# A change to a kernel

A Trainium2 kernel in Tile for eight cores. Each change is traced through the code before it is run; then its result is given, and at the end why.

## The inputs

From the reference program:

~~~python
D_MODEL = 1024
BATCH = 1
SEQ = 256
DEPTH = 2
GRID_W = 64
CTX_LEN = 256
HEAD_DIM = 64
ROPE_FREQS = HEAD_DIM // 4
ROPE_THETA = 10000.0
Q_BLOCK = 128
EPS = 1e-6
ATTN_SCALE = HEAD_DIM ** -0.5
FOURIER_GROUP_DIM = 64
FOURIER_GROUPS = (3 * D_MODEL // 8) // FOURIER_GROUP_DIM
FOURIER_WIDTH = FOURIER_GROUPS * FOURIER_GROUP_DIM
DIFF_HEADS = D_MODEL // 256
DIFF_QK_WIDTH = DIFF_HEADS * 2 * HEAD_DIM
DIFF_V_DIM = 2 * HEAD_DIM
DIFF_V_WIDTH = DIFF_HEADS * DIFF_V_DIM
GQA_Q_HEADS = D_MODEL // 128
GQA_GROUP = 4
GQA_KV_HEADS = GQA_Q_HEADS // GQA_GROUP
GQA_Q_WIDTH = GQA_Q_HEADS * HEAD_DIM
GQA_KV_WIDTH = GQA_KV_HEADS * HEAD_DIM
CONV_WIDTH = 3 * D_MODEL // 8
CONV_KERNEL = 31
N_BRANCHES = 4
D_FF = 4 * D_MODEL
N_MOD = 6
KV_SIZES = (DIFF_QK_WIDTH, DIFF_V_WIDTH, GQA_KV_WIDTH, GQA_KV_WIDTH)
REST_SIZES = (FOURIER_WIDTH, DIFF_QK_WIDTH, GQA_Q_WIDTH, 2 * CONV_WIDTH, N_BRANCHES * D_MODEL)
KV_COLS = sum(KV_SIZES)
IN_COLS = KV_COLS + sum(REST_SIZES)
~~~

The reference program's inputs, by name, type and shape, before any split over the cores:

~~~text
x: bfloat16 [1, 256, 1024]
c: bfloat16 [1, 1024]
ctx: bfloat16 [1, 256, 1024]
c_ctx: bfloat16 [1024]
w_mod: bfloat16 [2, 1024, 6144]
b_mod: bfloat16 [2, 6144]
g_pre_mix: bfloat16 [2, 1024]
g_post_mix: bfloat16 [2, 1024]
g_pre_mlp: bfloat16 [2, 1024]
g_post_mlp: bfloat16 [2, 1024]
w_in: bfloat16 [2, 1024, 7552]
q_norm: bfloat16 [2, 64]
k_norm: bfloat16 [2, 64]
diff_lambda: bfloat16 [2, 4, 64]
diff_subln: bfloat16 [2, 128]
conv_dw: bfloat16 [2, 31, 384]
conv_dw_bias: bfloat16 [2, 384]
conv_ln_g: bfloat16 [2, 384]
conv_ln_b: bfloat16 [2, 384]
w_br_fourier: bfloat16 [2, 384, 1024]
w_br_diff: bfloat16 [2, 512, 1024]
w_br_gqa: bfloat16 [2, 512, 1024]
w_br_conv: bfloat16 [2, 384, 1024]
w_out: bfloat16 [2, 1024, 1024]
w_ff1: bfloat16 [2, 1024, 4096]
w_ff2: bfloat16 [2, 4096, 1024]
~~~

## The kernel

This version passes the check below. Parts that the changes do not touch are left out, as marked.

~~~python
import contextlib
import math
import numpy as np
import ml_dtypes
from concourse import mybir
import concourse.bass as bass
BF = mybir.dt.bfloat16
H = mybir.dt.float16
F32 = mybir.dt.float32
A = mybir.ActivationFunctionType
ALU = mybir.AluOpType
AX = mybir.AxisListType
G8 = [list(range(8))]
# ... lines 14 to 61 left out
def kernel(tc, ins, outs):
# ... lines 63 to 70 left out
    def dep(frm, to, sync=False):
        tc.add_manual_dep(
            frm.ins, to.ins.name,
            mybir.DependencyInfo(mybir.DependencyClass.Sync if sync else mybir.DependencyClass.NoSync, mybir.DependencyReason.DATA),
            reason="order",
        )
    with tc.tile_pool(name="w", bufs=1) as wp, tc.tile_pool(name="act", bufs=1) as ap_, \
            tc.tile_pool(name="tmp", bufs=2) as tp, tc.tile_pool(name="sm", bufs=4) as sp, \
            tc.tile_pool(name="psA", bufs=4, space=bass.MemoryType.PSUM) as psA, \
            tc.tile_pool(name="psB", bufs=2, space=bass.MemoryType.PSUM) as psB, \
            tc.tile_pool(name="psC", bufs=2, space=bass.MemoryType.PSUM) as psC, contextlib.ExitStack() as ctx_:
        last_mm = {}
        ctx_.enter_context(tc.manual_schedule(engines={mybir.EngineType.PE}))
        def group(key, ps, pairs):
            n = len(pairs)
            first = last = None
            for i, (l, r) in enumerate(pairs):
                last = nc.tensor.matmul(ps, l, r, start=(i == 0), stop=(i == n - 1))
                if first is None:
                    first = last
            if key is not None:
                if key in last_mm:
                    dep(first, last_mm[key])
                last_mm[key] = last
            return last
        uid = [0]
        def U(s):
            uid[0] += 1
            return f"{s}_{uid[0]}"
        def bankA(dt=F32, n=512):
            return psA.tile([128, n], dt, name=U("psA"), tag="A")
        def bankB(dt=F32, n=512):
            return psB.tile([128, n], dt, name=U("psB"), tag="B")
        def bankC(dt=F32, n=512):
            return psC.tile([128, n], dt, name=U("psC"), tag="C")
        eps_t = ap_.tile([128, 1], F32, name="eps_t")
        nc.vector.memset(eps_t[:], EPS)
        epsf = ap_.tile([128, 1], F32, name="epsf")
        nc.vector.memset(epsf[:], EPS / 256)
        one_t = ap_.tile([128, 1], F32, name="one_t")
        nc.vector.memset(one_t[:], 1.0)
        st1 = ap_.tile([128, 128], BF, name="st1")
        st2 = ap_.tile([128, 128], BF, name="st2")
        st3 = ap_.tile([128, 128], BF, name="st3")
# ... lines 115 to 117 left out
        cc_raw = ap_.tile([128, 2], BF, name="cc_raw")
        nc.sync.dma_start(out=cc_raw[:, 0:1], in_=ins["c"][0].rearrange("(p o) -> p o", o=1))
        nc.sync.dma_start(out=cc_raw[:, 1:2], in_=ins["c_ctx"][:].rearrange("(p o) -> p o", o=1))
        wm = [None, None]
        def load_wm(l, eng, split):
            t = wp.tile([128, 6144], BF, name=f"wm{l}", tag="wm")
            wm[l] = t
            r = []
            for a, b in split:
                r.append(eng.dma_start(out=t[:, a:b], in_=ins["w_mod"][l][:, a:b]))
            return r
        wmt = wp.tile([128, 6144], BF, name="wm0", tag="wm")
        wm[0] = wmt
        nc.sync.dma_start(out=wmt[:, 0:2048], in_=ins["w_mod"][0][:, 0:2048])
        xin = {}
        xin_all = wp.tile([128, 4, 1024], BF, name="xin_all", tag="w2")
        for s in ("x", "ctx"):
            for i in range(2):
                t = xin_all[:, len(xin), :]
                nc.sync.dma_start(out=t, in_=ins[s][0, i * 128:(i + 1) * 128, :])
                xin[s, i] = t
        identb = ap_.tile([128, 128], BF, name="identb")
        nc.scalar.dma_start(out=identb[:], in_=idb_d[:, :])
        nc.scalar.dma_start(out=st1[0:96, :], in_=ins["b_mod"].rearrange("l (c p) -> (l c) p", p=128))
        nc.scalar.dma_start(out=st1[96:112, :], in_=ins["g_pre_mix"].rearrange("l (c p) -> (l c) p", p=128))
        cb = ap_.tile([128, 4, 128], H, name="cb")
        nc.scalar.dma_start(out=cb[:], in_=cb_d[:, :].rearrange("p (a b) -> p a b", a=4))
        ident, rotP, blk, ones = [cb[:, i, :] for i in range(4)]
        for l in range(2):
            nc.gpsimd.dma_start(out=st3[64 + 32 * l:64 + 32 * l + 31, 0:48], in_=ins["conv_dw"][l])
            nc.gpsimd.dma_start(out=st3[64 + 32 * l:64 + 32 * l + 30, 64:112], in_=ins["conv_dw"][l, 1:31, :])
        nc.gpsimd.dma_start(out=st2[48:50, 0:64], in_=ins["q_norm"][:, :])
        nc.gpsimd.dma_start(out=st2[48:50, 64:128], in_=ins["k_norm"][:, :])
# ... lines 151 to 154 left out
        own = ap_.tile([64, 1024], BF, name="own")
        lvt = ap_.tile([128, 2, 4, 64], BF, name="lvt")
        def late_params():
            def ld(out, in_):
                dep(nc.gpsimd.dma_start(out=out, in_=in_), gate[0])
            ld(st2[52:54, 0:48], ins["conv_dw_bias"][:, :])
            ld(st2[54:56, 0:48], ins["conv_ln_g"][:, :])
            ld(st2[56:58, 0:48], ins["conv_ln_b"][:, :])
            ld(st2[50:52, :], ins["diff_subln"][:, :])
            ld(st2[0:16, :], ins["g_post_mix"].rearrange("l (c p) -> (l c) p", p=128))
            ld(st2[16:32, :], ins["g_pre_mlp"].rearrange("l (c p) -> (l c) p", p=128))
            ld(st2[32:48, :], ins["g_post_mlp"].rearrange("l (c p) -> (l c) p", p=128))
            ld(lvt[:].rearrange("p l a d -> p (l a d)"), ins["diff_lambda"].rearrange("l a d -> (l a d)").partition_broadcast(128))
            ld(own[0:32, :], ins["x"][0, bass.ds(pid * 32, 32), :])
            ld(own[32:64, :], ins["ctx"][0, bass.ds(pid * 32, 32), :])
        W = {}
        chain = []
# ... lines 172 to 184 stand in the diff
            def ld(name, offs, width, total):
                t = wp.tile([128, 8, total], BF, name=f"{name}{l}", tag=name)
                W[name, l] = t
                for dst, o in offs:
                    eng.dma_start(out=t[:, :, dst:dst + width], in_=wi[:, bass.ds(o, width)].rearrange("(k p) f -> p k f", p=128))
                return t
            t3 = wp.tile([128, 8, 112], BF, name=f"wc{l}", tag="wc")
            W["wc", l] = t3
            nc.gpsimd.memset(t3[:, :, 48:64], 0.0)
            eng.dma_start(out=t3[:, :, 0:48], in_=wi[:, bass.ds(2688 + pid * 48, 48)].rearrange("(k p) f -> p k f", p=128))
            eng.dma_start(out=t3[:, :, 64:112], in_=wi[:, bass.ds(3072 + pid * 48, 48)].rearrange("(k p) f -> p k f", p=128))
# ... lines 196 to 198 left out
            t = wp.tile([128, 8, 256], BF, name=f"wtok{l}", tag="wtok")
            W["wtok", l] = t
# ... lines 201 to 203 left out
            t2 = wp.tile([128, 8, 128], BF, name=f"wg{l}", tag="wg")
            W["wg", l] = t2
# ... lines 206 to 208 left out
        def load_wgt(l, eng):
            wi = ins["w_in"][l]
            t4 = wp.tile([128, 8, 4, 128], BF, name=f"wgt{l}", tag="wgt")
            W["wgt", l] = t4
            for b in range(4):
                eng.dma_start(out=t4[:, :, b, :], in_=wi[:, bass.ds(3456 + b * 1024 + pid * 128, 128)].rearrange("(k p) f -> p k f", p=128))
        def load_br(l, eng):
            t = wp.tile([128, 4, 128], BF, name=f"wbd{l}", tag="wbd")
            W["wbd", l] = t
            eng.dma_start(out=t[:], in_=ins["w_br_diff"][l].rearrange("(k p) f -> p k f", p=128))
            t = wp.tile([128, 8, 128], BF, name=f"wbgf{l}", tag="wbgf")
            W["wbgf", l] = t
            eng.dma_start(out=t[0:64, :, :], in_=ins["w_br_gqa"][l].rearrange("(k p) f -> p k f", p=64))
            eng.dma_start(out=t[64:128, 0:6, :], in_=ins["w_br_fourier"][l].rearrange("(k p) f -> p k f", p=64))
            t = wp.tile([48, 8, 128], BF, name=f"wbc{l}", tag="wbc")
            W["wbc", l] = t
            eng.dma_start(out=t[:], in_=ins["w_br_conv"][l].rearrange("(k p) f -> p k f", p=48))
            t = wp.tile([128, 1024], BF, name=f"wo{l}", tag="wo")
            W["wo", l] = t
            eng.dma_start(out=t[:], in_=ins["w_out"][l])
        def load_ff(l, eng):
            t = wp.tile([128, 8, 512], BF, name=f"w1{l}", tag="w1")
            W["w1", l] = t
            eng.dma_start(out=t[:], in_=ins["w_ff1"][l].rearrange("(k p) f -> p k f", p=128))
            t = wp.tile([128, 4, 1024], BF, name=f"w2{l}", tag="w2")
            W["w2", l] = t
            eng.dma_start(out=t[:], in_=ins["w_ff2"][l].rearrange("(k p) f -> p k f", p=128))
        def gather(src, dst, pattern, stream, xns=3500):
            with tc.collective(replica_groups=G8, shared_outs=[dst], sems=1, stream=stream) as cc:
                (recv,) = cc.sems
# ... lines 239 to 249 stand in the diff
        nc.vector.tensor_scalar(cm[:], cc_raw[:], -40.0, None, op0=ALU.max)
        nc.scalar.activation(ce[:], cm[:], A.Exp, scale=-1.0)
        nc.vector.tensor_scalar(ce[:], ce[:], 1.0, None, op0=ALU.add)
        nc.vector.reciprocal(ce[:], ce[:])
        nc.vector.tensor_tensor(csil[:], ce[:], cc_raw[:], op=ALU.mult)
        mods = [ap_.tile([128, 48, 2], F32, name=f"mods{l}") for l in range(2)]
        def mod_part(l, c0, c1, stream):
            n = c1 - c0
            ps = bankC()
            for c in range(c0, c1):
                nc.tensor.matmul(ps[:, 2 * (c - c0):2 * (c - c0) + 2], wm[l][:, c * 128:(c + 1) * 128], csil[:], start=True, stop=True)
            src = ap_.tile([128, 2 * n], F32, name=U("msrc"))
            nc.vector.tensor_copy(src[:], ps[:, 0:2 * n])
            dst = ap_.tile([128, 8, 2 * n], F32, name=U("mdst"))
            trig = gather(src[:], dst[:], "R p f -> S p R f", stream, 5000)
            def fin():
                red = ap_.tile([128, 2 * n], F32, name=U("mred"))
                nc.vector.reduce_sum(red[:], dst[:].rearrange("p r f -> p f r"), axis=AX.X)
                nc.vector.tensor_tensor(mods[l][:, c0:c1, :], red[:].rearrange("p (c s) -> p c s", s=2), bmod[l][:, c0:c1].unsqueeze(2).to_broadcast([128, n, 2]), op=ALU.add)
            return trig, fin
        SH1, G1, GX1, SH2, G2, GX2 = {}, {}, {}, {}, {}, {}
        SI = {"x": 0, "ctx": 1}
        def mod_first(l):
            for s in ("x", "ctx"):
                si = SI[s]
                SH1[l, s] = mods[l][:, 0:8, si]
                t = ap_.tile([128, 8], F32, name=f"G1{l}{s}")
                nc.vector.scalar_tensor_tensor(t[:], mods[l][:, 8:16, si], 1.0, gpm[l], op0=ALU.add, op1=ALU.mult)
                G1[l, s] = t[:]
        def mod_rest(l, streams=("x", "ctx")):
            for s in streams:
                si = SI[s]
                t = ap_.tile([128, 8], F32, name=f"GX1{l}{s}")
                nc.vector.tensor_tensor(t[:], mods[l][:, 16:24, si], gpo[l], op=ALU.mult)
                GX1[l, s] = t[:]
                SH2[l, s] = mods[l][:, 24:32, si]
                t = ap_.tile([128, 8], F32, name=f"G2{l}{s}")
                nc.vector.scalar_tensor_tensor(t[:], mods[l][:, 32:40, si], 1.0, gpl[l], op0=ALU.add, op1=ALU.mult)
                G2[l, s] = t[:]
                t = ap_.tile([128, 8], F32, name=f"GX2{l}{s}")
                nc.vector.tensor_tensor(t[:], mods[l][:, 40:48, si], gpol[l], op=ALU.mult)
                GX2[l, s] = t[:]
# ... lines 292 to 294 left out
        def to_cols(st, pv):
            ps = bankC(BF, 128)
            nc.tensor.transpose(ps[:], st[:], identb[:])
            nc.vector.tensor_copy(pv[:], ps[:])
        bmod = [pv1[:, 48 * l:48 * l + 48] for l in range(2)]
        gpm = [pv1[:, 96 + 8 * l:104 + 8 * l] for l in range(2)]
        mod_trig, mod_fin = mod_part(0, 0, 16, "m")
        gate.append(mod_trig)
        late_params()
        to_cols(st1, pv1)
# ... lines 305 to 320 stand in the diff
                nc.scalar.activation(junk[:], xin[s, i], A.Square, accum_out=ssq[:, j:j + 1])
            jj = slice(2 * si, 2 * si + 2)
            nc.scalar.activation(rst[:, jj], ssq[:, jj], A.Ln, scale=1.0 / 1024, bias=eps_t[:])
            nc.scalar.activation(rst[:, jj], rst[:, jj], A.Exp, scale=-0.5)
            rhi = tp.tile([128, 2], H, name=U("rhi"), tag="rhi")
# ... lines 326 to 344 stand in the diff
                o = t[:, c, :]
                i_ = xnT[s][:, c, :]
                if c % 2 == 0:
# ... lines 348 to 353 stand in the diff
        ENG.dma_start(out=cs256[:], in_=cs256_d[:, :].rearrange("(k p) f -> p k f", p=128))
        ENG.dma_start(out=cs64[:], in_=cs64_d[:, :])
        xres = {}
        lam_init = [0.8 - 0.6 * math.exp(-0.3 * l) for l in range(2)]
        gpo = [pv2[:, 8 * l:8 * l + 8] for l in range(2)]
        gpl = [pv2[:, 16 + 8 * l:24 + 8 * l] for l in range(2)]
        gpol = [pv2[:, 32 + 8 * l:40 + 8 * l] for l in range(2)]
        qkn = [pv2[:, 48 + l:49 + l] for l in range(2)]
        dwb = [pv2[0:48, 52 + l:53 + l] for l in range(2)]
        lng = [pv2[0:48, 54 + l:55 + l] for l in range(2)]
# ... lines 364 to 368 left out
        def conv_weights(l):
            if l == 0:
                to_cols(st3, pv3)
            t = cdg[l]
            base = 64 + 32 * l
            for p0 in (0, 64):
                nc.vector.tensor_tensor(t[p0:p0 + 48, :, :], ident[p0:p0 + 48, p0:p0 + 48].unsqueeze(1).to_broadcast([48, 16, 48]),
                                        pv3[p0:p0 + 48, base:base + 32].rearrange("p (i two) -> p i two", two=2)[:, :, 0].unsqueeze(2).to_broadcast([48, 16, 48]), op=ALU.mult)
        def more_params():
            to_cols(st2, pv2)
            for l in range(2):
                t = ap_.tile([128, 1], F32, name=f"subl{l}")
                nc.vector.tensor_scalar(t[:], pv2[:, 50 + l:51 + l], 1.0 - lam_init[l], None, op0=ALU.mult)
                subl.append(t)
                t = ap_.tile([48, 1], F32, name=f"dwb16{l}")
                nc.vector.tensor_scalar(t[:], dwb[l], 1.0 / 16, None, op0=ALU.mult)
                dwb16.append(t[:])
        def lambdas():
# ... lines 387 to 392 left out
            nc.scalar.activation(le[:], ls[:], A.Exp)
            for l in range(2):
                t = ap_.tile([128, 1], F32, name=f"nlam{l}")
                nc.vector.tensor_tensor(t[:], le[:, 2 * l + 1:2 * l + 2], le[:, 2 * l:2 * l + 1], op=ALU.subtract)
                nc.vector.tensor_scalar(t[:], t[:], -lam_init[l], None, op0=ALU.add)
                nlam.append(t)
        def residual():
            pso = bankC(BF, 512)
            for c in range(8):
                nc.tensor.transpose(pso[:, c * 64:(c + 1) * 64], own[:, c * 128:(c + 1) * 128], identb[0:64, 0:64])
            pov = pso[:].rearrange("p (c s t) -> p c s t", c=8, s=2)
            for si, s in enumerate(("x", "ctx")):
                t = ap_.tile([128, 8, 32], F32, name=f"xres0{s}")
                nc.vector.tensor_copy(t[:], pov[:, :, si, :])
                xres[s] = t
        def sigmoid_from(out, in_, shape, scale=1.0, tagp="sg"):
            m = tp.tile(shape, F32, name=U("sgm"), tag=tagp + "m", bufs=2 if tagp == "gt" else 1)
            nc.vector.tensor_scalar(m[:], in_, -40.0, None, op0=ALU.max)
            nc.scalar.activation(m[:], m[:], A.Exp, scale=-1.0)
            nc.scalar.activation(m[:], m[:], A.Ln, bias=one_t[0:shape[0], :])
            nc.scalar.activation(out, m[:], A.Exp, scale=-1.0)
        KV = {}
        def rhs(l, s, c):
            return hT[l, s][:, c, :]
        def kv_tiles(l):
            dk = ap_.tile([128, 512], H, name=f"dk{l}", tag="dk", bufs=2)
            gk = ap_.tile([64, 512], H, name=f"gk{l}", tag="gk", bufs=2)
            v = ap_.tile([128, 4, 192], H, name=f"v{l}", tag="v", bufs=2)
# ... lines 421 to 427 stand in the diff
            group(None, ps[:, 0:256], [(W["wdk", l][:, c, :], rhs(l, s, c)) for c in range(8)])
            if s == "ctx":
                nc.scalar.activation(dk[:, 256:512], ps[:, 0:256], A.Copy)
                return
            kb = tp.tile([128, 256], H, name=U("kb"), tag="kb")
            nc.scalar.activation(kb[:], ps[:, 0:256], A.Copy)
            T_["dk", l] = (ps, kb)
        def p_dk2(l):
            ps, kb = T_["dk", l]
            dk = KV[l][0]
            ps2 = bankC()
            nc.tensor.matmul(ps2[:, 0:256], rotP, kb[:], start=True, stop=True)
            t1 = tp.tile([128, 256], F32, name=U("t1"), tag="t1")
            nc.vector.tensor_tensor(t1[:], ps[:, 0:256], rope[:, 0, :], op=ALU.mult)
            t2 = tp.tile([128, 256], F32, name=U("t2"), tag="t2")
            nc.vector.tensor_tensor(t2[:], ps2[:, 0:256], rope[:, 1, :], op=ALU.mult)
            nc.vector.tensor_tensor(dk[:, 0:256], t1[:], t2[:], op=ALU.add)
        def p_tok(l, s, kvonly=False):
# ... lines 446 to 448 left out
            ps = bankA()
            pv = ps[:].rearrange("p (i f) -> p i f", i=2)
            key = U("tok")
            for i in range(2):
                group(key, pv[:, i, 0:nw], [(hT[l, s][:, c, i * 128:(i + 1) * 128], W["wtok", l][:, c, 0:nw]) for c in range(8)])
# ... lines 454 to 458 left out
        def p_wg(l, s):
            ps = bankA()
            qk = ps[:, 0:256]
            group(None, qk, [(W["wg", l][:, c, :], rhs(l, s, c)) for c in range(8)])
            sq = tp.tile([128, 256], H, name=U("gsq"), tag="gsq")
            nc.scalar.activation(sq[:], qk, A.Square, scale=1.0 / 16)
            a = None
            if s == "x":
                a = tp.tile([128, 256], H, name=U("ga"), tag="ga")
                nc.scalar.activation(a[:], qk, A.Identity, scale=qkn[l], bias=0.0)
            T_["wg", l, s] = (ps, sq, a)
        def p_wg2(l, s, kvonly=False):
            ps, sq, a = T_["wg", l, s]
# ... lines 472 to 474 left out
            nc.tensor.matmul(ps3[:, 0:256], blk, sq[:], start=True, stop=True)
            r = tp.tile([128, 256], F32, name=U("gr"), tag="gr")
            nc.scalar.activation(r[:], ps3[:, 0:256], A.Ln, scale=256.0 / 64, bias=eps_t[:])
            nc.scalar.activation(r[:], r[:], A.Exp, scale=-0.5)
# ... lines 479 to 481 left out
            if s == "ctx":
# ... lines 483 to 485 left out
            else:
# ... lines 487 to 492 left out
                nc.vector.tensor_tensor(t1[:], t1[:], t2[:], op=ALU.add)
# ... lines 494 to 496 left out
        def p_dq(l, s):
            hq = tp.tile([128, 8, 128], H, name=U("hq"), tag="hq", bufs=1)
            nc.vector.tensor_copy(hq[:], hT[l, s][:, :, bass.ds(half * 128, 128)])
            ps = bankA()
            group(None, ps[:, 0:128], [(W["wdq", l][:, c, :], hq[:, c, :]) for c in range(8)])
            if s == "ctx":
                dq = tp.tile([128, 128], H, name=U("dq"), tag="dq")
                nc.scalar.activation(dq[:], ps[:, 0:128], A.Copy)
                T_["dq", l, s] = dq
            else:
                qb = tp.tile([128, 128], H, name=U("qb"), tag="qb")
                nc.scalar.activation(qb[:], ps[:, 0:128], A.Copy)
                T_["dqp", l] = (ps, qb)
        def p_dq2(l):
            ps, qb = T_["dqp", l]
            dq = tp.tile([128, 128], H, name=U("dq"), tag="dq")
            ps2 = bankC()
            nc.tensor.matmul(ps2[:, 0:128], rotP, qb[:], start=True, stop=True)
            t1 = tp.tile([128, 128], F32, name=U("q1"), tag="t1")
            nc.vector.tensor_tensor(t1[:], ps[:, 0:128], ropeh[:, 0, :], op=ALU.mult)
            t2 = tp.tile([128, 128], F32, name=U("q2"), tag="t2")
            nc.vector.tensor_tensor(t2[:], ps2[:, 0:128], ropeh[:, 1, :], op=ALU.mult)
            nc.vector.tensor_tensor(dq[:], t1[:], t2[:], op=ALU.add)
            T_["dq", l, "x"] = dq
        YC = {}
        def c_glu(l, s):
            ps = bankA()
            g = ps[0:112, 0:256]
            group(None, g, [(W["wc", l][:, c, :], rhs(l, s, c)) for c in range(8)])
            sg = tp.tile([48, 256], F32, name=U("cvs"), tag="cvs", bufs=1)
            sigmoid_from(sg[:], ps[64:112, 0:256], [48, 256], tagp="cv")
            vv = tp.tile([112, 288], H, name=U("vv"), tag="vv")
            nc.gpsimd.memset(vv[:], 0.0)
            nc.vector.tensor_tensor(vv[0:48, 15:271], ps[0:48, 0:256], sg[:], op=ALU.mult)
            nc.vector.tensor_tensor(vv[64:112, 14:270], ps[0:48, 0:256], sg[:], op=ALU.mult)
            T_["vv", l, s] = vv
        def c_taps(l, s):
            vv = T_["vv", l, s]
            pc = bankA()
            y = pc[0:48, 0:256]
            group(None, y, [(cdg[l][:, i, :], vv[:, 2 * i:2 * i + 256]) for i in range(16)])
            yb = tp.tile([48, 256], H, name=U("yb"), tag="yb")
            nc.scalar.activation(yb[:], y, A.Identity, bias=dwb[l])
            ysq = tp.tile([48, 256], H, name=U("ysq"), tag="ysq")
            nc.scalar.activation(ysq[:], y, A.Square, scale=1.0 / 16, bias=dwb16[l])
            T_["yb", l, s] = (yb, ysq)
        def c_stat(l, s):
            yb, ysq = T_["yb", l, s]
            pst = bankC()
            for i in range(2):
                nc.tensor.matmul(pst[:, 2 * i:2 * i + 1], yb[:, i * 128:(i + 1) * 128], ones[0:48, 0:1], start=True, stop=True)
                nc.tensor.matmul(pst[:, 2 * i + 1:2 * i + 2], ysq[:, i * 128:(i + 1) * 128], ones[0:48, 0:1], start=True, stop=True)
            st = tp.tile([128, 4], F32, name=U("cst"), tag="cst")
            nc.vector.tensor_copy(st[:], pst[:, 0:4])
            std = tp.tile([128, 8, 4], F32, name=U("cstd"), tag="cstd")
            gather(st[:], std[:], "R p f -> S p R f", "c" + s, 6000)
            T_["std", l, s] = std
        def c_ln(l, s):
# ... lines 555 to 572 left out
        def c_out(l, s):
            abf, abl = T_["abf", l, s]
            yb = T_["yb", l, s][0]
            pb = bankC()
            key = U("cb")
# ... lines 578 to 589 left out
            dst = tp.tile([48, 8, 256], H, name=U("ycd"), tag="ycd")
# ... lines 591 to 598 left out
        def f_a(l, s):
            u = U_F[l, s]
            ps = bankA()
            group(None, ps[0:64, :], [(u[:, i, :], cs256[:, i, :]) for i in range(2)])
            a = tp.tile([64, 512], H, name=U("fa"), tag="fa")
            nc.scalar.activation(a[:], ps[0:64, :], A.Copy)
            T_["fa", l, s] = a
        def f_b(l, s):
            a = T_["fa", l, s]
            y1 = y1_tile(l, s)
            ps2 = bankC()
            group(None, ps2[64:128, 0:256], [(cs64[:, 64 * i:64 * i + 64], a[:, 256 * i:256 * i + 256]) for i in range(2)])
            nc.scalar.activation(y1[64:128, 128:384], ps2[64:128, 0:256], A.Copy)
# ... lines 612 to 656 left out
        def a_gt(l, s):
            nk = keys_of(s)[1]
            nt = nk // 128
            pT = tp.tile([128, 4, 256], H, name=U("pT"), tag="pT", bufs=1)
            for i in range(2):
                p = T_["pT", l, s][i]
                pt = bankC(H, 512)
                for t in range(nt):
                    nc.tensor.transpose(pt[:, t * 128:(t + 1) * 128], p[:, t * 128:(t + 1) * 128], ident)
# ... lines 666 to 669 left out
                else:
                    nc.scalar.activation(o, i_, A.Copy)
            T_["gT", l, s] = pT
        def a_dv(l, s):
# ... lines 674 to 676 left out
            po = bankB()
            o = po[:, 0:128]
            group(None, o, [(v[:, t0 + t, 0:128], aT[:, t * 128:(t + 1) * 128]) for t in range(nk // 128)])
            osq = tp.tile([128, 128], BF, name=U("osq"), tag="osq")
            nc.scalar.activation(osq[:], o, A.Square)
            T_["do", l, s] = (o, osq)
        def a_gv(l, s):
# ... lines 684 to 687 left out
            po = bankB()
            group(None, po[0:64, 0:256], [(v[:, t0 + t, 128:192], pT[:, t, :]) for t in range(nk // 128)])
            nc.scalar.activation(y1[0:64, 128:384], po[0:64, 0:256], A.Copy)
        def a_dn(l, s):
# ... lines 692 to 696 left out
            nc.scalar.activation(rr[:], pn[:, 0:128], A.Ln, scale=1.0 / 128, bias=eps_t[:])
            nc.scalar.activation(rr[:], rr[:], A.Exp, scale=-0.5)
            nc.vector.scalar_tensor_tensor(y1[:, 0:128], o, subl[l][:], rr[:], op0=ALU.mult, op1=ALU.mult)
            dst = tp.tile([128, 8, 384], H, name=U("y1d"), tag="y1d")
            gather(y1[:], dst[:], "R p f -> S p R f", s, 6000)
            YS[l, s] = dst
        SG = {}
        def gates(l, s, h):
            if h == 0:
                SG[l, s] = tp.tile([128, 4, 256], H, name=U("sgt"), tag="sgt")
            sg = SG[l, s]
            b0 = 2 * h
            ps = bankA()
            key = U("gt")
            for b in range(2):
                group(key, ps[:, b * 256:(b + 1) * 256], [(W["wgt", l][:, c, b0 + b, :], rhs(l, s, c)) for c in range(8)])
            sigmoid_from(sg[:, b0:b0 + 2, :].rearrange("p b t -> p (b t)"), ps[:], [128, 512], tagp="gt")
        def m_att(l, s):
            d = YS[l, s]
            z1 = bankA()
            z2 = bankA()
            k1, k2 = U("z"), U("z")
            gf = W["wbgf", l]
# ... lines 720 to 724 left out
            group(k1, z1[:, 256:512], [(W["wbd", l][:, h, :], d[:, 2 * h:2 * h + 2, 0:128]) for h in range(4)])
            m1 = tp.tile([128, 512], H, name=U("m1"), tag="m1")
            nc.vector.tensor_tensor(m1[:], z1[:], SG[l, s][:, 0:2, :].rearrange("p b t -> p (b t)"), op=ALU.mult)
            T_["m", l, s] = (z2, k2, m1)
        def m_conv(l, s):
            z2, k2, m1 = T_["m", l, s]
            yc = YC[l, s]
            group(k2, z2[:, 256:512], [(W["wbc", l][:, r, :], yc[:, r, :]) for r in range(8)])
            m2 = tp.tile([128, 512], H, name=U("m2"), tag="m2", bufs=1)
            nc.vector.tensor_tensor(m2[:], z2[:], SG[l, s][:, 2:4, :].rearrange("p b t -> p (b t)"), op=ALU.mult)
            nc.vector.tensor_tensor(m1[:], m1[:], m2[:], op=ALU.add)
# ... lines 736 to 823 stand in the diff
        p_dq(0, X)
        c_taps(0, X)
        p_wg2(0, X)
        c_glu(0, C)
        p_dq2(0)
        c_stat(0, X)
        p_dk(0, C)
        p_tok(0, C)
        p_wg(0, C)
        lambdas()
# ... lines 834 to 911 stand in the diff
        p_tok(1, C, True)
        p_wg(1, C)
        a_ds(1, X)
        p_wg2(1, C, True)
        gates(1, X, 1)
        a_gs(1, X)
        c_ln(1, X)
        c_out(1, X)
        a_dt(1, X)
        a_gt(1, X)
        a_dv(1, X)
        a_gv(1, X)
        a_dn(1, X)
# ... lines 925 to 941 stand in the diff
~~~

## The check

Each version is built for the chip and then run in the instruction-level simulator with its race detector on. The run must end, and the outputs must be finite and agree with the reference within bounds. A version can fail by a data race, a semaphore race, a deadlock, NaN or inf, wrong values, a read of memory that it has not written, or a refusal by the build. The simulator fills memory that was never written with NaN and refuses most reads of bytes that still belong to an earlier tile. Tile gives a tile its slot at its first write; tiles of one tag take their slots in the order in which the code first writes them, while other ready work may be reordered; a deadlock over slots is found when the kernel is built.

## Change 1, to the kernel above

~~~diff
--- before.py
+++ after.py
@@ -172,13 +172,16 @@
         class Eng:
             def dma_start(self, out, in_):
                 i = nc.sync.dma_start(out=out, in_=in_)
-                if len(chain) >= 2:
-                    dep(i, chain[-2], sync=True)
+                if len(chain) >= depth[0]:
+                    dep(i, chain[-depth[0]], sync=True)
                 elif gate:
                     dep(i, gate[0], sync=False)
+                if hold:
+                    dep(i, hold[0], sync=True)
+                    hold.clear()
                 chain.append(i)
                 return i
-        gate = []
+        gate, hold, depth = [], [], [4]
         ENG = Eng()
         def load_win(l, eng):
             wi = ins["w_in"][l]
@@ -239,11 +242,14 @@
                 inc = cc.remote_dma_broadcast_einops(dst, src, remote_sem=recv, repeat=pattern)
                 cc.wait_inc(recv, inc, acquire=[dst], expected_ns=xns)
                 return cc.last_trigger
-        def rscatter(src, dst, pattern, stream):
-            with tc.collective(replica_groups=G8, shared_outs=[dst], shared_ins=[src], sems=1, stream=stream) as cc:
+        def exchange(src, dst, stream):
+            with tc.collective(replica_groups=G8, shared_outs=[dst], sems=1, stream=stream) as cc:
                 (recv,) = cc.sems
-                inc = cc.remote_dma_broadcast_einops(dst, src, remote_sem=recv, reduce=pattern, op=ALU.add)
-                cc.wait_inc(recv, inc, acquire=[dst], acquire_for_writing=[src], expected_ns=3500)
+                inc = cc.remote_dma_broadcast_einops(dst, src, remote_sem=recv, rearrange="R p S f -> S p R f")
+                cc.wait_inc(recv, inc, acquire=[dst], expected_ns=3000)
+        T_ = {}
+        start_ = contextlib.ExitStack()
+        start_.enter_context(tc.manual_schedule(engines={mybir.EngineType.DVE, mybir.EngineType.Activation}))
         csil = ap_.tile([128, 2], H, name="csil")
         ce = ap_.tile([128, 2], F32, name="ce")
         cm = ap_.tile([128, 2], F32, name="cm")
@@ -305,16 +311,17 @@
         hT = {}
         ssq = ap_.tile([128, 4], F32, name="ssq")
         rst = ap_.tile([128, 4], F32, name="rst")
-        xnT = {}
-        for si, s in enumerate(("x", "ctx")):
-            pst = []
+        xnT, xps = {}, {}
+        def x_tr(s):
+            xps[s] = []
             for hf in range(2):
                 ps = bankA(BF, 1024)
-                pst.append(ps)
+                xps[s].append(ps)
                 for i in range(2):
                     for c in range(4):
                         nc.tensor.transpose(ps[:, c * 256 + i * 128:c * 256 + i * 128 + 128], xin[s, i][:, (4 * hf + c) * 128:(4 * hf + c + 1) * 128], identb[:])
-            hl = []
+        def x_rms(s):
+            si = SI[s]
             for i in range(2):
                 j = 2 * si + i
                 junk = wp.tile([128, 1024], H, name=U("junk"), tag="wo")
@@ -326,19 +333,19 @@
             nc.vector.tensor_copy(rhi[:], rst[:, jj])
             rlo = tp.tile([128, 2], H, name=U("rlo"), tag="rlo")
             nc.vector.tensor_tensor(rlo[:], rst[:, jj], rhi[:], op=ALU.subtract)
+            T_["rhl", s] = (rhi, rlo)
+        def x_norm(s):
             rb = bankC()
             key = U("rb")
             for i in range(2):
-                group(key, rb[:, i * 128:i * 128 + 128], [(h_[:, i:i + 1].to_broadcast([128, 128]), ident) for h_ in (rhi, rlo)])
+                group(key, rb[:, i * 128:i * 128 + 128], [(h_[:, i:i + 1].to_broadcast([128, 128]), ident) for h_ in T_["rhl", s]])
             rbs = tp.tile([128, 256], F32, name=U("rbs"), tag="rbs", bufs=1)
             nc.scalar.activation(rbs[:], rb[:, 0:256], A.Copy)
             t = wp.tile([128, 8, 256], F32, name=f"xnT{s}", tag="w1" if s == "x" else "wgt")
             xnT[s] = t
             for hf in range(2):
-                nc.vector.tensor_tensor(t[:, 4 * hf:4 * hf + 4, :], pst[hf][:].rearrange("p (c t) -> p c t", c=4), rbs[:].unsqueeze(1).to_broadcast([128, 4, 256]), op=ALU.mult)
-        mod_fin()
-        mod_first(0)
-        for s in ("x", "ctx"):
+                nc.vector.tensor_tensor(t[:, 4 * hf:4 * hf + 4, :], xps[s][hf][:].rearrange("p (c t) -> p c t", c=4), rbs[:].unsqueeze(1).to_broadcast([128, 4, 256]), op=ALU.mult)
+        def x_mod(s):
             t = ap_.tile([128, 8, 256], H, name=f"hT0{s}", tag=f"hT{s}")
             hT[0, s] = t
             for c in range(8):
@@ -348,6 +355,15 @@
                     nc.vector.tensor_scalar(o, i_, G1[0, s][:, c:c + 1], SH1[0, s][:, c:c + 1], op0=ALU.mult, op1=ALU.add)
                 else:
                     nc.scalar.activation(o, i_, A.Identity, scale=G1[0, s][:, c:c + 1], bias=SH1[0, s][:, c:c + 1])
+        x_tr("x")
+        x_rms("x")
+        x_norm("x")
+        mod_fin()
+        mod_first(0)
+        x_mod("x")
+        start_.close()
+        x_tr("ctx")
+        x_rms("ctx")
         load_win(0, ENG)
         load_wgt(0, ENG)
         nc.vector.tensor_copy(ropeh[:], rope[:, :, bass.ds(half * 128, 128)])
@@ -421,7 +437,6 @@
             KV[l] = (dk, gk, v)
         QS = {}
         U_F = {}
-        T_ = {}
         def p_dk(l, s):
             dk, gk, v = KV[l]
             ps = bankA()
@@ -736,88 +751,99 @@
             mg = tp.tile([128, 256], H, name=U("mg"), tag="mg")
             nc.vector.tensor_tensor(mg[:], m1[:, 0:256], m1[:, 256:512], op=ALU.add)
             T_["mg", l, s] = mg
-        def m_out(l, s):
-            mg = T_["mg", l, s]
-            src = tp.tile([128, 8, 256], H, name=U("osrc"), tag="rsrc")
-            for c0 in range(0, 8, 2):
+        def send(s, hf, groups):
+            src = tp.tile([128, 8, 128], H, name=U("osrc"), tag="rsrc", bufs=4)
+            for k in range(2):
                 ps = bankA()
                 key = U("o")
                 for c in range(2):
-                    group(key, ps[:, c * 256:(c + 1) * 256], [(W["wo", l][:, (c0 + c) * 128:(c0 + c + 1) * 128], mg[:])])
-                out = src[:, c0:c0 + 2, :].rearrange("p c t -> p (c t)")
-                if c0 % 4 == 0:
-                    nc.scalar.activation(out, ps[:], A.Copy)
+                    group(key, ps[:, c * 256:(c + 1) * 256], groups(4 * hf + 2 * k + c))
+                out = src[:, :, 64 * k:64 * k + 64].rearrange("p s (c t) -> p c s t", c=2)
+                in_ = ps[:].rearrange("p (c s t) -> p c s t", c=2, s=8)
+                if k == 0:
+                    nc.scalar.activation(out, in_, A.Copy)
                 else:
-                    nc.vector.tensor_copy(out, ps[:])
-            z = tp.tile([128, 8, 32], H, name=U("oz"), tag="rz")
-            rscatter(src[:], z[:], "R p c (S t) -> S p c t", s)
-            T_["z", s] = z
+                    nc.vector.tensor_copy(out, in_)
+            z = tp.tile([128, 8, 128], H, name=U("oz"), tag="rz", bufs=4)
+            exchange(src[:], z[:], s)
+            T_["z", s, hf] = z
+        def m_out(l, s):
+            mg = T_["mg", l, s]
+            for hf in range(2):
+                send(s, hf, lambda c: [(W["wo", l][:, c * 128:(c + 1) * 128], mg[:])])
         def bc(v):
             return v.unsqueeze(2).to_broadcast([128, 8, 32])
-        def rms_bcast(src, tag, eps=None):
-            sq = tp.tile([128, 8, 32], BF, name=U("nsq"), tag=tag + "sq")
-            nc.scalar.activation(sq[:], src, A.Square)
+        def ssum(sq):
             ps = bankC()
             group(None, ps[:, 0:32], [(ones, sq[:, c, :]) for c in range(8)])
-            r = tp.tile([128, 32], F32, name=U("nr"), tag=tag + "r")
-            nc.scalar.activation(r[:], ps[:, 0:32], A.Ln, scale=1.0 / 1024, bias=(eps or eps_t)[:])
+            return ps
+        def rstd(ps, eps):
+            r = tp.tile([128, 32], F32, name=U("nr"), tag="nr")
+            nc.scalar.activation(r[:], ps[:, 0:32], A.Ln, scale=1.0 / 1024, bias=eps[:])
             nc.scalar.activation(r[:], r[:], A.Exp, scale=-0.5)
             return r[:].unsqueeze(1).to_broadcast([128, 8, 32])
-        def add_branch(s, z, gx, eps=None):
-            r = rms_bcast(z[:], "pa", eps)
+        def x_sum(s, gx):
+            ps = bankB()
+            key = U("xs")
+            for hf in range(2):
+                z = T_["z", s, hf]
+                group(key, ps[:, 128 * hf:128 * hf + 128], [(ident, z[:, r, :]) for r in range(8)])
+            zz = ps[:, 0:256].rearrange("p (c t) -> p c t", c=8)
+            sq = tp.tile([128, 8, 32], BF, name=U("nsq"), tag="nsq")
+            nc.scalar.activation(sq[:], zz, A.Square)
             t = tp.tile([128, 8, 32], F32, name=U("nt"), tag="nt")
-            nc.vector.tensor_tensor(t[:], z[:], bc(gx), op=ALU.mult)
+            nc.vector.tensor_tensor(t[:], zz, bc(gx), op=ALU.mult)
+            T_["xs", s] = (sq, t)
+        def x_add(s, eps, last=False):
+            sq, t = T_["xs", s]
+            r = rstd(ssum(sq), eps)
             nc.vector.tensor_tensor(t[:], t[:], r, op=ALU.mult)
-            xn = tp.tile([128, 8, 32], F32, name=U("xn"), tag="xn" + s)
+            if last:
+                xn = tp.tile([128, 8, 32], BF, name=U("xb"), tag="xb")
+            else:
+                xn = tp.tile([128, 8, 32], F32, name=U("xn"), tag="xn" + s)
             nc.vector.tensor_tensor(xn[:], t[:], xres[s][:], op=ALU.add)
             xres[s] = xn
-        def renorm(s, g, sh, name):
+            if not last:
+                sq = tp.tile([128, 8, 32], BF, name=U("nsq"), tag="nsq")
+                nc.scalar.activation(sq[:], xn[:], A.Square)
+                T_["xs2", s] = sq
+        def x_nrm(s, g, sh, name):
             x = xres[s]
-            r = rms_bcast(x[:], "pb")
             t = tp.tile([128, 8, 32], F32, name=U("ht"), tag="nt")
             nc.vector.tensor_tensor(t[:], x[:], bc(g), op=ALU.mult)
+            r = rstd(ssum(T_["xs2", s]), eps_t)
             nc.vector.tensor_tensor(t[:], t[:], r, op=ALU.mult)
             h = tp.tile([128, 8, 32], H, name=U("hsrc"), tag="hsrc")
             nc.vector.tensor_tensor(h[:], t[:], bc(sh), op=ALU.add)
-            dst = ap_.tile([128, 8, 256], H, name=U(name), tag=name + s)
+            dst = ap_.tile([128, 8, 256], H, name=U(name), tag="hT" + s)
             gather(h[:], dst[:].rearrange("p c (r t) -> p c r t", t=32), "R p c t -> S p c R t", s)
             return dst
-        def m_ff1(l, s, h):
-            f = tp.tile([128, 4, 256], H, name=U("ff"), tag="ff")
-            for q0 in range(0, 4, 2):
-                ps = bankA()
-                key = U("f1")
-                for q in range(2):
-                    group(key, ps[:, q * 256:(q + 1) * 256], [(W["w1", l][:, c, (q0 + q) * 128:(q0 + q + 1) * 128], h[:, c, :]) for c in range(8)])
-                rl = tp.tile([128, 512], H, name=U("rl"), tag="rl")
-                nc.scalar.activation(rl[:], ps[:], A.Relu, scale=0.25)
-                nc.vector.tensor_tensor(f[:, q0:q0 + 2, :].rearrange("p q t -> p (q t)"), rl[:], rl[:], op=ALU.mult)
-            T_["ff", s] = f
-        def m_ff2(l, s):
+        def m_ff1(l, s, hf):
+            h = hT["m", l, s]
+            if hf == 0:
+                T_["ff", s] = tp.tile([128, 4, 256], H, name=U("ff"), tag="ff")
             f = T_["ff", s]
-            src = tp.tile([128, 8, 256], H, name=U("fsrc"), tag="rsrc")
-            for c0 in range(0, 8, 2):
-                ps = bankA()
-                key = U("f2")
-                for c in range(2):
-                    group(key, ps[:, c * 256:(c + 1) * 256], [(W["w2", l][:, q, (c0 + c) * 128:(c0 + c + 1) * 128], f[:, q, :]) for q in range(4)])
-                out = src[:, c0:c0 + 2, :].rearrange("p c t -> p (c t)")
-                if c0 % 4 == 0:
-                    nc.scalar.activation(out, ps[:], A.Copy)
-                else:
-                    nc.vector.tensor_copy(out, ps[:])
-            z = tp.tile([128, 8, 32], H, name=U("fz"), tag="rz")
-            rscatter(src[:], z[:], "R p c (S t) -> S p c t", s)
-            T_["z", s] = z
-        def post_mix(l, s):
-            add_branch(s, T_["z", s], GX1[l, s])
-            hT["m", l, s] = renorm(s, G2[l, s], SH2[l, s], "hm")
+            q0 = 2 * hf
+            ps = bankA()
+            key = U("f1")
+            for q in range(2):
+                group(key, ps[:, q * 256:(q + 1) * 256], [(W["w1", l][:, c, (q0 + q) * 128:(q0 + q + 1) * 128], h[:, c, :]) for c in range(8)])
+            rl = tp.tile([128, 512], H, name=U("rl"), tag="rl")
+            nc.scalar.activation(rl[:], ps[:], A.Relu, scale=0.25)
+            nc.vector.tensor_tensor(f[:, q0:q0 + 2, :].rearrange("p q t -> p (q t)"), rl[:], rl[:], op=ALU.mult)
+            return ps
+        def m_ff2(l, s, hf):
+            f = T_["ff", s]
+            send(s, hf, lambda c: [(W["w2", l][:, q, c * 128:(c + 1) * 128], f[:, q, :]) for q in range(4)])
         X, C = "x", "ctx"
         kv_tiles(0)
         c_glu(0, X)
         conv_weights(0)
         p_dk(0, X)
+        x_norm(C)
         p_tok(0, X)
+        x_mod(C)
         p_dk2(0)
         more_params()
         p_wg(0, X)
@@ -834,78 +860,90 @@
         c_taps(0, C)
         p_wg2(0, C)
         f_a(0, X)
+        c_stat(0, C)
         a_ds(0, X)
-        c_stat(0, C)
+        f_b(0, X)
         a_gs(0, X)
-        f_b(0, X)
         gates(0, X, 0)
+        p_dq(0, C)
         a_dt(0, X)
-        p_dq(0, C)
+        c_ln(0, X)
+        c_out(0, X)
         a_gt(0, X)
         a_dv(0, X)
-        c_ln(0, X)
-        c_out(0, X)
+        gates(0, X, 1)
         a_gv(0, X)
         a_dn(0, X)
-        gates(0, X, 1)
+        depth[0] = 2
+        load_br(0, ENG)
+        ENG.dma_start(out=wmt[:, 2048:6144], in_=ins["w_mod"][0][:, 2048:6144])
+        load_ff(0, ENG)
+        load_win(1, ENG)
         a_ds(0, C)
         a_gs(0, C)
         f_a(0, C)
-        load_br(0, ENG)
-        ENG.dma_start(out=wmt[:, 2048:6144], in_=ins["w_mod"][0][:, 2048:6144])
-        load_ff(0, ENG)
-        residual()
+        c_ln(0, C)
+        c_out(0, C)
+        gates(0, C, 0)
         f_b(0, C)
         a_dt(0, C)
         a_gt(0, C)
-        gates(0, C, 0)
+        residual()
         a_dv(0, C)
         a_gv(0, C)
-        c_ln(0, C)
-        c_out(0, C)
         a_dn(0, C)
         m_att(0, X)
         m_conv(0, X)
+        _, fin = mod_part(0, 16, 48, "m")
+        m_out(0, X)
         gates(0, C, 1)
-        m_out(0, X)
-        _, fin = mod_part(0, 16, 48, "m")
-        m_att(0, C)
-        m_conv(0, C)
-        load_win(1, ENG)
-        load_wgt(1, ENG)
         fin()
         mod_rest(0)
+        m_att(0, C)
+        x_sum(X, GX1[0, X])
+        m_conv(0, C)
+        x_add(X, eps_t)
         m_out(0, C)
-        load_wm(1, ENG, [(0, 6144)])
+        x_nrm_ = x_nrm
+        hT["m", 0, X] = x_nrm(X, G2[0, X], SH2[0, X], "hm")
+        conv_weights(1)
+        x_sum(C, GX1[0, C])
+        x_add(C, eps_t)
+        first = m_ff1(0, X, 0)
+        hT["m", 0, C] = x_nrm(C, G2[0, C], SH2[0, C], "hm")
+        m_ff1(0, X, 1)
+        m_ff2(0, X, 0)
+        m_ff2(0, X, 1)
+        load_wm(1, ENG, [(0, 3072), (3072, 6144)])
+        load_wgt(1, ENG)
         load_br(1, ENG)
-        post_mix(0, X)
-        conv_weights(1)
+        m_ff1(0, C, 0)
+        m_ff1(0, C, 1)
+        x_sum(X, GX2[0, X])
         _, fin = mod_part(1, 0, 48, "m")
-        m_ff1(0, X, hT["m", 0, X])
-        post_mix(0, C)
-        m_ff2(0, X)
-        m_ff1(0, C, hT["m", 0, C])
-        m_ff2(0, C)
+        m_ff2(0, C, 0)
+        x_add(X, epsf)
+        m_ff2(0, C, 1)
         fin()
         mod_first(1)
         mod_rest(1, (X,))
         load_ff(1, ENG)
-        for s in (X, C):
-            add_branch(s, T_["z", s], GX2[0, s], epsf)
-            hT[1, s] = renorm(s, G1[1, s], SH1[1, s], "hT")
-            if s == X:
-                kv_tiles(1)
-                c_glu(1, X)
-                p_dk(1, X)
-                p_tok(1, X)
-                p_dk2(1)
-                p_wg(1, X)
-                c_taps(1, X)
-                p_dq(1, X)
-                p_wg2(1, X)
-                c_stat(1, X)
-                p_dq2(1)
-                f_a(1, X)
+        hT[1, X] = x_nrm(X, G1[1, X], SH1[1, X], "hT")
+        kv_tiles(1)
+        x_sum(C, GX2[0, C])
+        x_add(C, epsf)
+        c_glu(1, X)
+        hT[1, C] = x_nrm(C, G1[1, C], SH1[1, C], "hT")
+        p_dk(1, X)
+        p_tok(1, X)
+        p_dk2(1)
+        p_wg(1, X)
+        c_taps(1, X)
+        p_dq(1, X)
+        p_wg2(1, X)
+        c_stat(1, X)
+        p_dq2(1)
+        f_a(1, X)
         gates(1, X, 0)
         f_b(1, X)
         p_dk(1, C)
@@ -925,17 +963,22 @@
         m_att(1, X)
         m_conv(1, X)
         m_out(1, X)
-        post_mix(1, X)
-        m_ff1(1, X, hT["m", 1, X])
-        m_ff2(1, X)
-        add_branch(X, T_["z", X], GX2[1, X], epsf)
-        xb = tp.tile([128, 8, 32], BF, name="xb")
-        nc.vector.tensor_copy(xb[:], xres["x"][:])
+        x_sum(X, GX1[1, X])
+        x_add(X, eps_t)
+        hT["m", 1, X] = x_nrm(X, G2[1, X], SH2[1, X], "hm")
+        m_ff1(1, X, 0)
+        m_ff1(1, X, 1)
+        m_ff2(1, X, 0)
+        m_ff2(1, X, 1)
+        x_sum(X, GX2[1, X])
+        x_add(X, epsf, last=True)
+        xb = xres[X]
         ps = bankC(BF, 1024)
         for c in range(8):
             nc.tensor.transpose(ps[0:32, c * 128:(c + 1) * 128], xb[:, c, :], identb[:])
         ob = tp.tile([32, 1024], BF, name="ob", bufs=1)
-        nc.vector.tensor_copy(ob[:], ps[0:32, :])
+        nc.vector.tensor_copy(ob[:, 0:512], ps[0:32, 0:512])
+        nc.scalar.activation(ob[:, 512:1024], ps[0:32, 512:1024], A.Copy)
         od = wp.tile([32, 8, 1024], BF, name="od", tag="wm")
         gather(ob[:], od[:], "R p f -> S p R f", "x")
         nc.sync.dma_start(out=outs[0][0].rearrange("(r t) d -> t r d", t=32), in_=od[:])
~~~

### Trace

1. Hunks in order.
   - `Eng`: the chain depth becomes `depth[0]` (4, later 2), and a `hold` list is added.
   - `rscatter` becomes `exchange`, with no reduce and no `acquire_for_writing`. `T_` moves up. A manual schedule for DVE and Activation opens as `start_`.
   - The input normalisation splits into `x_tr`, `x_rms`, `x_norm` and `x_mod` (bankA, bankC, tags "wo", "w1", "wgt", "hT"+s). The x stream runs at once. For ctx, only `x_tr` and `x_rms` run before `load_win(0, ENG)` and `load_wgt(0, ENG)`.
   - `m_out` and `m_ff2` go through `send` (tags "rsrc" and "rz", 4 bufs each). `x_sum` adds the eight slices on PE into bankB. `x_add` and `x_nrm` replace `add_branch` and `renorm`, and tag "hm" merges into "hT".
   - The body order changes: `x_norm(C)` comes after `p_dk(0, X)`, and `x_mod(C)` after `p_tok(0, X)`. The loads and layer 1 are reordered. The tail splits the `ob` copy between DVE and ACT.

2. `Eng`. Is each name defined before use? `gate, hold, depth = [], [], [4]` precedes every call, and `dma_start` reads them at call time. `chain[-depth[0]]` is guarded by `len(chain) >= depth[0]`. No printed line appends to `hold`, so that branch stays idle. Dependencies always point to earlier DMAs.

3. `exchange` layout. For half hf, `send` writes `src[:, :, 64*k:64*k+64]` viewed as `p c s t`: 2 channels of 32 tokens for each of 8 ranks. With k = 0, 1 the columns are 0..63 and 64..127, covering 4 channels x 32. In PSUM, `c s t` = 2*8*32 = 512, one fp32 bank. Receiver slice r is 128 wide and lands in `ps[:, 128*hf:...]`, so `c=8` over 256 columns is channels 0..7. The values agree with a sum over ranks.

4. `x_sum` PSUM. Two groups share one bankB bank. For hf = 0, eight matmuls finish. For hf = 1, the first matmul has `start` and clears the written bits of the bank, but not its data. The key goes through `dep`, so the second group follows the completed first. By the Trainium skill's PSUM page only the bits are cleared, so columns 0..127 keep their sums. `ident` and `z` are both fp16 in SBUF.

5. Tag "hT"+s with one buffer, for x: `hT0x`, then layer 0's `hm` tile, then `hT1x`, then layer 1's `hm` tile. The last reader of `hT0x` is `gates(0, X, 1)`, coded before `x_nrm(X, ...)`. The last reader of layer 0's `hm` tile is `m_ff1(0, X, 1)`, before layer 1's `x_nrm`. For ctx, `gates(0, C, 1)` likewise precedes `x_nrm(C, ...)`. The slots turn over in order.

6. bankA under the split. `x_tr("x")` takes 2 of 4 slots and `x_tr("ctx")` the other 2. The x slots are freed by `x_norm("x")`. Then `c_glu(0, X)` and `p_dk(0, X)` take those two, and `x_norm(C)` would free the ctx pair before `p_tok(0, X)`. Four slots suffice, provided `x_norm(C)` can run.

7. Can `x_norm(C)` run? It allocates `t = wp.tile([128, 8, 256], F32, name=f"xnT{s}", tag="w1" if s == "x" else "wgt")`, so for ctx the tag is "wgt". The pool is `tc.tile_pool(name="w", bufs=1)`, and no `bufs=` override appears on this call or on `load_wgt`'s: `t4 = wp.tile([128, 8, 4, 128], BF, name=f"wgt{l}", tag="wgt")`. Each is 8 KiB per partition, and they share a single slot.

8. Order of first writes in that slot. In the old code the `xnT` loop wrote both streams before `load_wgt(0, ENG)`, so `xnTctx` came first and `wgt0` followed once the hT writes had read it. In the new code the sequence is `x_rms("ctx")`, `load_win(0, ENG)`, `load_wgt(0, ENG)`, and only later, after `p_dk(0, X)`, `x_norm(C)`. So `wgt0` takes the slot with its four DMAs, and `xnTctx` must wait until `wgt0` is released.

9. When is `wgt0` released? Its readers are the `gates` matmuls on `W["wgt", l]`: `gates(0, X, 0)`, `gates(0, X, 1)`, `gates(0, C, 0)` and `gates(0, C, 1)`. All are coded well after `x_norm(C)`. The release needs the last of them.

10. Can the gates run ahead of the ctx work? PE is under `tc.manual_schedule(engines={mybir.EngineType.PE})`, which the body does not close, so PE keeps code order. Before `gates(0, X, 0)` stand `p_dk(0, C)`, `p_tok(0, C)` and `c_glu(0, C)`, whose matmuls read `rhs(0, "ctx", c)`, that is `hT[0, "ctx"]`. That tile is written by `x_mod(C)`, reading `xnT["ctx"]`. `gates(0, C, *)` itself also reads the ctx hT.

11. The cycle: `xnTctx` needs the slot of `wgt0`; `wgt0` is released by `gates(0, C, 1)`; that matmul needs `hT[0, "ctx"]`; that needs `xnTctx`. Even with free PE order the data edge through `gates(0, C, 1)` closes it. Could the DMA of `wgt0` be moved after `xnTctx`? Tiles of one tag are first written in code order, so it cannot.

12. Does the same happen to x? `xnTx` uses "w1", and its next user is `load_ff(0, ENG)`, coded after `x_mod("x")`. `junk` on "wo" is read and written before `load_br(0, ENG)`. `xin_all` on "w2" is read by `x_tr` and `x_rms` before `load_ff`. Only "wgt" is inverted.

13. Remaining places. "rsrc" is 4 x 2 KiB against 2 x 4 KiB. "rz" grows by about 7 KiB, while dropping "hm" frees 8 KiB. In the tail, DVE and ACT both read one bank of `ps`; the tracker orders two engines on the same bank. `xb = xres[X]` is the bf16 tile written by `x_add(..., last=True)`.

14. Weighing: the arithmetic and PSUM use hold up, but the single "wgt" slot is claimed by `wgt0` before `xnTctx`, whose data `wgt0`'s last reader needs. No schedule escapes this, and a slot deadlock is found when the kernel is built, ahead of any simulated access. The forecast is a deadlock.

Verdict before the run: it deadlocks (chance of passing: 3 in 100).

### Result

The version deadlocked.

~~~text
concourse.bass_interp.DeadlockException: Deadlock detected!
Tile wc1_834 (needed by I-835, InstMemset from kernel.py::196) is waiting for a slot of tag 'wc' of pool 'w' (bufs=1); all of that tag's slots are held by wc0_303.
Tile xnTctx_376 (needed by I-377, InstTensorTensor from kernel.py::347) is waiting for a slot of tag 'wgt' of pool 'w' (bufs=1); all of that tag's slots are held by wgt0_319.
If the tiles on a line above must be live at the same time, raise bufs= for their tag or give some of them another tag.
Core 0, ins I-400, InstTensorScalarPtr from kernel.py::355 deadlocked waiting for instruction I-377, InstTensorTensor from kernel.py::347 to complete in instruction I-400
Core 0, ins I-401, InstActivation from kernel.py::357 deadlocked waiting for instruction I-377, InstTensorTensor from kernel.py::347 to complete in instruction I-401
Core 0, ins I-402, InstTensorScalarPtr from kernel.py::355 deadlocked waiting for instruction I-377, InstTensorTensor from kernel.py::347 to complete in instruction I-402
Core 0, ins I-403, InstActivation from kernel.py::357 deadlocked waiting for instruction I-377, InstTensorTensor from kernel.py::347 to complete in instruction I-403
Core 0, ins I-489, InstMatmult from kernel.py::88 deadlocked waiting for instruction I-400, InstTensorScalarPtr from kernel.py::355 to complete in instruction I-489
Core 0, ins I-490, InstMatmult from kernels/tile_own_fe121a0
~~~

## Trying a fix

Steps 8 to 11 found it: I-377 writes xnTctx_376, wgt0_319 holds the one slot, and I-400 to I-403 await I-377. wc1_834 is likely downstream, behind c_glu(0, C). The message is cut. Loading wgt0 after x_mod(C) restores the old slot order.

~~~diff
--- before.py
+++ after.py
@@ -366,5 +366,4 @@
         x_rms("ctx")
         load_win(0, ENG)
-        load_wgt(0, ENG)
         nc.vector.tensor_copy(ropeh[:], rope[:, :, bass.ds(half * 128, 128)])
         ENG.dma_start(out=cs256[:], in_=cs256_d[:, :].rearrange("(k p) f -> p k f", p=128))
@@ -845,4 +844,5 @@
         p_tok(0, X)
         x_mod(C)
+        load_wgt(0, ENG)
         p_dk2(0)
         more_params()
~~~

xnTctx now takes the wgt slot first, x_mod(C) reads it, and wgt0 follows, well before gates(0, X, 0). Nothing printed between needs W["wgt", 0], and cs256 and cs64 now precede it in the chain. No space is added. wc1 follows wc0 after c_glu(0, C). The remaining risk is a second fault in exchange, the reordered layers or the left-out lines that the build deadlock hid; the printed slot orders agree. Chance of passing: 77 in 100.

The patched version passed the check.

The pass confirms that the two edits together remove the slot cycle and that no second fault that the check can report lay behind it; the patched version was not run on a chip. The run does not show that `wc1_834` was only a consequence by itself, but no edit touched "wc". The patch cures the fault. It gives up starting `wgt0`'s four loads before `x_mod(C)` has read `xnTctx`. Another tag for `xnTctx`, such as "w1", is another place to mend.

## Why change 1 failed

Two tiles that share a tag with one slot must not be live together, and the tile coded first must be able to finish without the second. The slot order comes from the check's statement that tiles of one tag are first written in code order. Before the change, one input loop wrote `xnTctx` and a second read it, both ahead of `load_wgt(0, ENG)`, and that order protected the slot.

On a chip. The build stops while the instructions are being ordered, so no program exists and nothing reaches a chip.

The trace in hindsight. The forecast of a deadlock was right, and steps 7 to 11 decided it. Step 12 says that `junk` is read, but no printed line reads it: the `A.Square` activation only writes it, and the slot order given there still holds.

Step 2 leans on left-out lines for `hold`, since only printed lines were searched for an append. It also says that dependencies always point to earlier DMAs, but the `elif gate:` branch points to `gate[0]`, the `cc.last_trigger` of the first `mod_part`; that trigger is coded earlier too, and it needs none of the `ENG` loads, so no cycle comes of it. The trace did not mention `wc1`. The patched version keeps the `exchange`, `x_sum` and tail code of steps 3, 4 and 13 and passes the check, so the doubts about them are settled as far as the simulator reaches.

To carry over. When a change moves a tile's first write past another tile of the same single-buffer tag, check whether any access of the tile that now holds the slot needs, through any chain of data, slots or fixed engine order, the tile that now waits for it.
